# A change to a kernel

A Trainium2 kernel in Tile. Each change is traced through the code before it is run; then its result is given, and at the end why.

## The inputs

From the reference program:

~~~python
D_MODEL = 2048
BATCH = 1
SEQ = 256
DEPTH = 1
GRID_W = 64
CTX_LEN = 256
HEAD_DIM = 128
N_Q_HEADS = 16
N_KV_HEADS = 4
Q_PER_KV = N_Q_HEADS // N_KV_HEADS
WINDOW = 128
BLOCK = 128
ROPE_THETA = 10000.0
GLA_HEADS = 4
GLA_DK = D_MODEL // 2 // GLA_HEADS
GLA_DV = D_MODEL // GLA_HEADS
GLA_LOWRANK = 16
GLA_GATE_NORM = 16.0
GLA_CHUNK = 64
D_FF = 5632
CONV_W = 3
EPS = 1e-6
ATTN_WIDTH = N_Q_HEADS * HEAD_DIM
KV_WIDTH = N_KV_HEADS * HEAD_DIM
GLA_K_WIDTH = GLA_HEADS * GLA_DK
GLA_V_WIDTH = GLA_HEADS * GLA_DV
IN_SPLITS = (ATTN_WIDTH, KV_WIDTH, KV_WIDTH, GLA_K_WIDTH, GLA_K_WIDTH, GLA_V_WIDTH, GLA_V_WIDTH,
             GLA_LOWRANK, GLA_LOWRANK, D_MODEL, D_MODEL)
IN_WIDTH = sum(IN_SPLITS)
kernel_name = "hybrid_swa_gla_convffn_prefix_dit"
_drawn_inputs = setup_inputs
def setup_inputs(seed: int = 0) -> dict:
    key = jax.random.key(seed)
    ks = jax.random.split(key, 24)
    D, L = D_MODEL, DEPTH
    def nrm(k, shape, s):
        return jax.random.normal(k, shape, jnp.float32) * s
    return {
        "x": nrm(ks[0], (BATCH, SEQ, D), 1.0),
        "c": nrm(ks[1], (BATCH, D), 1.0),
        "ctx": nrm(ks[2], (BATCH, CTX_LEN, D), 1.0),
        "c_ctx": nrm(ks[3], (D,), 1.0),
        "w_mod": nrm(ks[4], (L, D, 6 * D), 0.5 * D ** -0.5),
        "b_mod": nrm(ks[5], (L, 6 * D), 0.02),
        "g_mix": 1.0 + nrm(ks[6], (L, D), 0.05),
        "w_in": nrm(ks[7], (L, D, IN_WIDTH), D ** -0.5),
        "q_norm": 1.0 + nrm(ks[8], (L, HEAD_DIM), 0.05),
        "k_norm": 1.0 + nrm(ks[9], (L, HEAD_DIM), 0.05),
        "attn_sink": nrm(ks[10], (L, N_Q_HEADS), 0.5),
        "w_gate_f": nrm(ks[11], (L, GLA_LOWRANK, GLA_K_WIDTH), GLA_LOWRANK ** -0.5),
        "b_gate_f": nrm(ks[12], (L, GLA_K_WIDTH), 0.1),
        "w_gate_b": nrm(ks[13], (L, GLA_LOWRANK, GLA_K_WIDTH), GLA_LOWRANK ** -0.5),
        "b_gate_b": nrm(ks[14], (L, GLA_K_WIDTH), 0.1),
        "gla_norm": 1.0 + nrm(ks[15], (L, GLA_DV), 0.05),
        "w_attn_o": nrm(ks[16], (L, ATTN_WIDTH, D), ATTN_WIDTH ** -0.5),
        "w_gla_o": nrm(ks[17], (L, GLA_V_WIDTH, D), GLA_V_WIDTH ** -0.5),
        "w_out": nrm(ks[18], (L, D, D), D ** -0.5),
        "g_ffn": 1.0 + nrm(ks[19], (L, D), 0.05),
        "w_up": nrm(ks[20], (L, D, 2 * D_FF), D ** -0.5),
        "conv_w": nrm(ks[21], (L, CONV_W, 2 * D_FF), CONV_W ** -0.5),
        "conv_b": nrm(ks[22], (L, 2 * D_FF), 0.02),
        "w_down": nrm(ks[23], (L, D_FF, D), D_FF ** -0.5),
    }
def setup_inputs(seed=0):
    import zlib
    import numpy as np
    out = dict(_drawn_inputs(seed))
    spreads = {}
    factors = {'b_mod': 2.771,
     'g_mix': 4.929,
     'q_norm': 8.0,
     'k_norm': 8.0,
     'attn_sink': 8.0,
     'w_gate_f': 3.885,
     'b_gate_f': 8.0,
     'w_gate_b': 4.315,
     'b_gate_b': 8.0,
     'gla_norm': 8.0,
     'g_ffn': 3.663,
     'conv_b': 8.0}
    for name, (base, spread) in spreads.items():
        noise = np.random.default_rng([zlib.crc32(name.encode()), seed]).standard_normal(out[name].shape)
        drawn = base * np.exp(spread * noise) if base else spread * noise
        out[name] = __import__('jax').numpy.asarray(drawn.astype(out[name].dtype))
    for name, factor in factors.items():
        out[name] = (out[name] * factor).astype(out[name].dtype)
    return out
~~~

## The kernel

This version passes the check below. Parts that the changes do not touch are left out, as marked.

~~~python
from contextlib import ExitStack
import numpy as np
import concourse.bass as bass
import concourse.tile as tile
from concourse import mybir
F32 = mybir.dt.float32
F32R = mybir.dt.float32r
U8 = mybir.dt.uint8
AF = mybir.ActivationFunctionType
ALU = mybir.AluOpType
AX = mybir.AxisListType
PSUM = bass.MemoryType.PSUM
P = 128
D = 2048
T = 256
KT = D // P
HD = 128
GRID_W = 64
EPS = 1e-6
NEG = -3.0e38
QA, KA, VA, QB, KB, VB, RB = 0, 2048, 2560, 3072, 4096, 5120, 7168
LR, GA, GB = 9216, 9248, 11296
NCOL = 128 + 4 * 88 + 16
MODB = [(0, 1), (1, 1)] + [(t, 2) for t in range(2, 16, 2)]
DFF = 5632
SCALE = HD ** -0.5
def layer_kernel(ctx, tc, A, out):
    nc = tc.nc
    V, S, G, PE = nc.vector, nc.scalar, nc.gpsimd, nc.tensor
    pool = lambda *a, **k: ctx.enter_context(tc.tile_pool(*a, **k))
    cst = pool(name="cst", bufs=1)
    big = pool(name="big", bufs=16)
    wr = pool(name="wr", bufs=7)
    wh = pool(name="wh", bufs=3)
    f2 = pool(name="f2", bufs=1)
    sm = pool(name="sm", bufs=4)
    dram = pool(name="dram", bufs=1, space=bass.MemoryType.DRAM)
    acc = pool(name="acc", bufs=4, space=PSUM)
    ps = pool(name="ps", bufs=1, space=PSUM)
    w_in = A["w_in"][0]
    w_mod = A["w_mod"][0]
    F2_BUFS = {"fa": 4, "fb": 4, "fc": 6, "mod": 2}
    def M(name, shape, dt=F32):
        return big.tile(shape, dt, name=name, tag="M")
    def W2(tag, name, shape, dt=F32):
        return f2.tile(shape, dt, name=name, tag=tag, bufs=F2_BUFS[tag])
    def bank(name, shape=(P, 512), side=False):
        return ps.tile(list(shape), F32, name=name, tag="side" if side else "main", bufs=3 if side else 1)
    def split(hi, lo, src):
        S.activation(hi, src, AF.Copy)
        V.tensor_tensor(lo, src, hi.bitcast(F32), op=ALU.subtract)
    last, pin = [None], [None]
    def mm(*a, **k):
        last[0] = PE.matmul(*a, **k).ins
    def after(i):
        if pin[0] is not None:
            tc.add_manual_dep(i.ins, pin[0].name, mybir.DependencyInfo(
                mybir.DependencyClass.NoSync, mybir.DependencyReason.DATA), reason="place among the products")
        return i
    def mm_b(*a, **k):
        return after(PE.matmul(*a, **k))
    def turn_b(*a):
        return after(PE.transpose(*a))
    chain = [None]
    def load(dst, src):
        d = nc.sync.dma_start(dst, src).ins
        if chain and chain[-1] is None:
            chain[:] = [d]
        elif chain:
            tc.add_manual_dep(d, chain[-1].name, mybir.DependencyInfo(
                mybir.DependencyClass.NoSync, mybir.DependencyReason.DATA), reason="order of loads")
            chain[:] = [d]
        return d
    cT = sm.tile([P, KT, 2], F32, name="cT", tag="t128", bufs=2)
    nc.scalar.dma_start(cT, A["k_cT"])
    sel = cst.tile([P, 34], F32, name="sel")
    nc.scalar.dma_start(sel, A["k_sel"])
    cols = cst.tile([P, NCOL], F32, name="cols")
    nc.scalar.dma_start(cols, A["k_cols"])
    ident = cst.tile([P, P], F32, name="ident")
    G.dma_start(ident, A["k_ident"])
    ones = cst.tile([P, P], F32, name="ones")
    V.memset(ones, 1.0)
    cS = W2("fb", "cS", [P, KT, 32])
    V.memset(cS, 0.0)
    ccol = cst.tile([P, KT], F32, name="ccol")
    silu_c = S.activation(cS[:, :, 0:2], cT, AF.Silu)
    with tc.issue_after(silu_c.ins):
        S.preload_act_table_set("natural_log_exp_and_others")
    V.tensor_copy(ccol, cS[:, :, 0])
    bmod, gmix, gffn = cols[:, 0:96], cols[:, 96:112], cols[:, 112:128]
    cw0, cw1, cw2, cb = (cols[:, 128 + 88 * i:216 + 88 * i] for i in range(4))
    nbg = cols[:, 480:496]
    bsc1 = cst.tile([P, KT], F32, name="bsc1")
    V.tensor_scalar(bsc1, bmod[:, 16:32], 1.0, None, op0=ALU.add)
    bg_steps = []
    bg_rate = [0.0, 0.0]
    beside = []
    later = []
    def defer(n, fn):
        later.append([n, fn])
    def flush():
        while later:
            later.pop(0)[1]()
    def tick():
        pin[0] = last[0]
        for e in later:
            e[0] -= 1
        due = [e for e in later if e[0] < 0]
        later[:] = [e for e in later if e[0] >= 0]
        for e in due:
            e[1]()
        if beside:
            beside[2] += beside[1]
            while beside[2] >= 1.0:
                beside[2] -= 1.0
                next(beside[0], None)
        bg_rate[1] += bg_rate[0]
        while bg_rate[1] >= 1.0 and bg_steps:
            bg_rate[1] -= 1.0
            bg_steps.pop(0)()
        pin[0] = None
    def wload(src):
        n = src.shape[0] // P
        raw = wr.tile([P, 2, 512], F32, name="raw", tag="raw")
        load(raw[:, 0:n, :], src.rearrange("(c p) d -> p c d", p=P))
        return raw
    def wsplit(src):
        raw = wload(src)
        with tc.high_priority():
            hi = wh.tile([P, 2, 512], F32R, name="whi", tag="whi")
            lo = wh.tile([P, 2, 512], F32R, name="wlo", tag="wlo")
            n = src.shape[0] // P
            split(hi[:, 0:n, :], lo[:, 0:n, :], raw[:, 0:n, :])
        return hi, lo
    def proj_nat(w, r0, c0, kts, lhs, evac, get=wsplit):
        banks = [acc.tile([P, 512], F32, name="acc", tag="acc") for _ in lhs]
        for k0 in kts[::2]:
            tick()
            nk = min(2, kts[-1] + 1 - k0)
            hi, lo = get(w[r0 + k0 * P:r0 + (k0 + nk) * P, c0:c0 + 512])
            for i, l in enumerate(lhs):
                for k in range(nk):
                    kt = k0 + k
                    ahi, alo = l(kt)
                    mm(banks[i], ahi, hi[:, k, :], start=(kt == kts[0]), stop=False)
                    mm(banks[i], alo, hi[:, k, :], start=False, stop=False)
            for i, l in enumerate(lhs):
                for k in range(nk):
                    kt = k0 + k
                    mm(banks[i], l(kt)[0], lo[:, k, :], start=False, stop=(kt == kts[-1]))
        for i in range(len(lhs)):
            evac(i, banks[i])
    def proj_T(w, c0, kts, rhs, evac, get=wsplit):
        n = len(rhs)
        per = 2 // n
        banks = [acc.tile([P, 512], F32, name="acc", tag="acc") for _ in range(4 // per)]
        for k0 in kts[::2]:
            tick()
            nk = min(2, kts[-1] + 1 - k0)
            hi, lo = get(w[k0 * P:(k0 + nk) * P, c0:c0 + 512])
            for part in range(2):
                for f in range(4):
                    for k in range(nk):
                        kt = k0 + k
                        w_ = (lo if part else hi)[:, k, f * P:(f + 1) * P]
                        for i, r in enumerate(rhs):
                            b = (f % per) if n == 1 else i
                            o = banks[f // per][:, b * T:(b + 1) * T]
                            ahi, alo = r(kt)
                            mm(o, w_, ahi, start=(kt == kts[0] and b == 0 and part == 0),
                                      stop=(kt == kts[-1] and part == 1), skip_group_check=True)
                            if part == 0:
                                mm(o, w_, alo, start=False, stop=False, skip_group_check=True)
        for i in range(len(banks)):
            evac(i, banks[i])
    def proj_pair(w, c0, kts, pair, banks, evac):
        for k0 in kts[::2]:
            tick()
            nk = min(2, kts[-1] + 1 - k0)
            hi, lo = wsplit(w[k0 * P:(k0 + nk) * P, c0:c0 + 512])
            for f in range(4):
                for k in range(nk):
                    mm(banks[f], hi[:, k, f * P:(f + 1) * P], pair(k0 + k),
                              start=(k0 + k == kts[0]), stop=False, skip_group_check=True)
            for f in range(4):
                for k in range(nk):
                    mm(banks[f][:, 0:T], lo[:, k, f * P:(f + 1) * P], pair(k0 + k)[:, 0, :],
                              start=False, stop=(k0 + k == kts[-1]), skip_group_check=True)
        for f in range(4):
            evac(f, banks[f])
    ALL = list(range(KT))
    def mod_both(b):
        t0, n = MODB[b]
        w = 2 * n * P
        nk = 2048 // w
        src = A[f"k_wm{b}"]
        raws, a = [], []
        def get(i):
            raw = M("mraw", [P, nk, w])
            load(raw, src[i].rearrange("p (k w) -> p k w", k=nk))
            raws.append(raw)
        def step(i):
            if i == 0:
                a.append(bank(f"pm{b}", (P, w), side=True))
            for k in range(nk):
                kt = i * nk + k
                q = 32 * (kt % 4)
                PE.matmul(a[0][q:q + 32, :], cS[:, kt, :], raws[i][:, k, :], start=(kt < 4), stop=(kt >= 12))
            if i == 16 // nk - 1:
                tr = W2("fb", "mtr", [P, w])
                V.tensor_copy(tr, a[0])
                pc = bank(f"pcol{b}", (P, 2, n, 2))
                for part in range(2):
                    for j in range(n):
                        PE.matmul(pc[:, part, j, :], tr[:, (part * n + j) * P:(part * n + j + 1) * P], sel[:, 0:2],
                                  start=True, stop=True)
                for part, dst, add in ((0, shift1, bmod), (1, scale1, bsc1)):
                    d = dst[:, :, t0:t0 + n]
                    V.tensor_tensor(d, pc[:, part].rearrange("p n s -> p s n"),
                                    add[:, t0:t0 + n].unsqueeze(1).to_broadcast([P, 2, n]), op=ALU.add)
                d = scale1[:, :, t0:t0 + n]
                V.tensor_tensor(d, d, gmix[:, t0:t0 + n].unsqueeze(1).to_broadcast([P, 2, n]), op=ALU.mult)
        n_ = 16 // nk
        return [lambda i=i: get(i) for i in range(n_)], [lambda i=i: step(i) for i in range(n_)]
    def mod_latent(parts, put=lambda fn: defer(3, fn)):
        seq = [(part, dst, j, k0) for part, dst in parts for j in range(4) for k0 in range(0, KT, 2)]
        raws, a = {}, []
        def get(i):
            if i < len(seq) and i not in raws:
                part, _, j, k0 = seq[i]
                c0 = part * D + j * 512
                raws[i] = wload(w_mod[k0 * P:k0 * P + 256, c0:c0 + 512])
        def step(i):
            part, dst, j, k0 = seq[i]
            get(i)
            get(i + 1)
            if k0 == 0:
                a[:] = [W2("mod", "macc", [P, 512])]
            raw = raws[i]
            for k in range(2):
                kt = k0 + k
                if kt == 0:
                    V.tensor_scalar(a[0], raw[:, 0, :], ccol[:, 0:1], None, op0=ALU.mult)
                else:
                    V.scalar_tensor_tensor(a[0], raw[:, k, :], ccol[:, kt:kt + 1], a[0],
                                           op0=ALU.mult, op1=ALU.add)
            if k0 == KT - 2:
                tr = W2("mod", "mtr", [P, 16, 32])
                V.transpose(tr.rearrange("p a c -> p (a c)"), a[0])
                rs = sm.tile([P, 16], F32, name="mrs", tag="mrs", bufs=2)
                V.tensor_reduce(rs, tr, op=ALU.add, axis=AX.X)
                def out():
                    pc = bank("pcl", (32, 16))
                    mm_b(pc, sel[:, 0:32], rs, start=True, stop=True)
                    pv = pc.rearrange("p (a b) -> p b a", b=4)
                    d = dst[:, 4 * j:4 * j + 4]
                    for b4 in range(4):
                        V.tensor_copy(d[32 * b4:32 * b4 + 32, :], pv[:, b4, :])
                    b0 = part * 16 + j * 4
                    V.tensor_tensor(d, d, bmod[:, b0:b0 + 4], op=ALU.add)
                put(out)
        return [lambda i=i: step(i) for i in range(len(seq))]
    def rows_from_cols(name, col):
        pt = bank("pt_" + name, (KT, P), side=True)
        turn_b(pt, col, ident)
        row = sm.tile([KT, P], F32, name="row", tag="t128", bufs=2)
        S.activation(row, pt, AF.Copy)
        d = dram.tile([KT, P], F32, name="d" + name)
        G.dma_start(d, row)
        r = M(name, [P, D])
        G.dma_start(r, d.rearrange("k p -> (k p)").partition_broadcast(P))
        return r
    shift1 = cst.tile([P, 2, KT], F32, name="shift1")
    scale1 = cst.tile([P, 2, KT], F32, name="scale1")
    shift2 = cst.tile([P, KT], F32, name="shift2")
    scale2 = cst.tile([P, KT], F32, name="scale2")
    gcol1 = cst.tile([P, KT], F32, name="gcol1")
    gcol2 = cst.tile([P, KT], F32, name="gcol2")
    def rms_scale(ss, n, shape):
        v = sm.tile(shape, F32, name="msq", tag="msq")
        r = sm.tile(shape, F32, name="rstd", tag="rstd")
        t = sm.tile(shape, F32, name="newt", tag="newt")
        V.tensor_scalar(v, ss, 1.0 / n, EPS, op0=ALU.mult, op1=ALU.add)
        S.activation(r, v, AF.Ln)
        S.activation(r, r, AF.Exp, scale=-0.5)
        V.tensor_tensor(t, r, r, op=ALU.mult)
        V.tensor_tensor(t, t, v, op=ALU.mult)
        V.tensor_scalar(t, t, -0.5, 1.5, op0=ALU.mult, op1=ALU.add)
        V.tensor_tensor(r, r, t, op=ALU.mult)
        return r
    def token_rows(tag, name, cols):
        pr = bank("pr", (P, T), side=True)
        for t in range(2):
            dg = sm.tile([P, P], F32, name="dg", tag="t128", bufs=2)
            V.tensor_scalar(dg, ident, cols[:, t:t + 1], None, op0=ALU.mult)
            PE.matmul(pr[:, t * P:(t + 1) * P], ones[:, 0:P], dg, start=True, stop=True)
        r = W2(tag, name, [P, T])
        S.activation(r, pr, AF.Copy)
        return r
    groups = [(0, 1), (1, 1), (2, 2), (4, 4), (8, 4), (12, 4)]
    xr, rrow1 = [], []
    def load_tokens(s):
        ps_ = bank("pss", (P, T), side=True)
        src = A["k_cxT" if s else "k_xT"]
        for h in range(2):
            x_ = M(f"xr{s}{h}", [P, 8, T])
            load(x_, src[h])
            xr.append(x_)
            sq = M("sq", [P, 8, T])
            for g in range(2):
                k4 = slice(4 * g, 4 * g + 4)
                if g:
                    V.tensor_tensor(sq[:, k4, :], x_[:, k4, :], x_[:, k4, :], op=ALU.mult)
                else:
                    S.activation(sq[:, k4, :], x_[:, k4, :], AF.Square)
                for k in range(4 * g, 4 * g + 4):
                    PE.matmul(ps_, ones[:, 0:P], sq[:, k, :], start=(h == 0 and k == 0), stop=(h == 1 and k == 7))
        vt = W2("fb", "vt", [P, 2, T])
        v, t = vt[:, 0, :], vt[:, 1, :]
        r = W2("fa", f"rrow{s}", [P, T])
        V.tensor_scalar(v, ps_, 1.0 / D, EPS, op0=ALU.mult, op1=ALU.add)
        S.activation(r, v, AF.Ln)
        S.activation(r, r, AF.Exp, scale=-0.5)
        V.tensor_tensor(t, r, r, op=ALU.mult)
        V.tensor_tensor(t, t, v, op=ALU.mult)
        V.tensor_scalar(t, t, -0.5, 1.5, op0=ALU.mult, op1=ALU.add)
        V.tensor_tensor(r, r, t, op=ALU.mult)
        rrow1.append(r)
    def h_tok(s, t):
        return lambda kt: (hh[s][kt // 8][:, kt % 8, t * P:(t + 1) * P],
                           hl[s][kt // 8][:, kt % 8, t * P:(t + 1) * P])
    def h_all(s):
        return lambda kt: (hh[s][kt // 8][:, kt % 8, :], hl[s][kt // 8][:, kt % 8, :])
    h_x = [h_tok(0, 0), h_tok(0, 1)]
    h_xc = h_x + [h_tok(1, 0), h_tok(1, 1)]
    def affine_split(hi, lo, xk, row, scale, shift):
        V.scalar_tensor_tensor(xk, xk, scale, row, op0=ALU.mult, op1=ALU.mult)
        S.activation(hi, xk, AF.Identity, bias=shift)
        V.scalar_tensor_tensor(lo, xk, shift, hi.bitcast(F32), op0=ALU.add, op1=ALU.subtract)
    def affine_group(s, t0, n):
        for kt in range(t0, t0 + n):
            if kt % 8 == 0:
                hh[s].append(M(f"h{s}{kt // 8}hi", [P, 8, T], F32R))
                hl[s].append(M(f"h{s}{kt // 8}lo", [P, 8, T], F32R))
            xk = xr[2 * s + kt // 8][:, kt % 8, :]
            affine_split(hh[s][kt // 8][:, kt % 8, :], hl[s][kt // 8][:, kt % 8, :], xk, rrow1[s],
                         scale1[:, s, kt:kt + 1], shift1[:, s, kt:kt + 1])
    def add_to(dst, first):
        def evac(i, b):
            if first:
                S.activation(dst(i), b, AF.Copy)
            else:
                V.tensor_tensor(dst(i), dst(i), b, op=ALU.add)
        return evac
    hh, hl = [[], []], [[], []]
    mods = [mod_both(b) for b in range(len(MODB))]
    of_group = [[b for b, (t, _) in enumerate(MODB) if t0 <= t < t0 + n] for t0, n in groups]
    def mods_of(g):
        return [f for b in of_group[g] for gs in zip(*mods[b]) for f in gs]
    for gi, (t0, n) in enumerate(groups):
        kts = ALL[t0:t0 + n]
        if gi == 0:
            load_tokens(0)
            for f in mods_of(0):
                f()
        while bg_steps:
            bg_steps.pop(0)()
        if gi + 1 < len(groups):
            bg_steps.extend(mods_of(gi + 1))
            ticks = 6 if gi == 0 else 4 * ((n + 1) // 2)
            bg_rate[:] = [1.3 * len(bg_steps) / ticks + 0.01, 0.0]
        affine_group(0, t0, n)
        if gi == 0:
            qb0 = [W2("fc", "qb0", [P, 512]) for _ in range(4)]
        for j in range(2):
            proj_T(w_in, QB + j * 512, kts, [h_all(0)], add_to(lambda i, j=j: qb0[2 * j + i], gi == 0))
        if gi == 0:
            kbt = M("kb0", [P, 4, 512])
            vb0 = M("vb0", [P, 4, 512])
            kept = {}
            def once(key):
                def get(src):
                    if key not in kept:
                        kept[key] = wsplit(src)
                    return kept[key]
                return get
            for s in range(2):
                if s:
                    load_tokens(1)
                    affine_group(1, t0, n)
                def k_evac(i, b, s=s):
                    S.activation(kbt[:, 2 * i:2 * i + 2, s * T:(s + 1) * T], b.rearrange("p (f t) -> p f t", f=2),
                                 AF.Copy)
                proj_T(w_in, KB, kts, [h_all(s)], k_evac, once("k"))
                proj_nat(w_in, 0, VB, kts, h_xc[2 * s:2 * s + 2],
                         add_to(lambda i, s=s: vb0[:, 2 * s + i, :], True), once("v"))
        else:
            affine_group(1, t0, n)
            proj_T(w_in, KB, kts, [h_all(0), h_all(1)], add_to(lambda i: kbt[:, i, :], False))
            proj_nat(w_in, 0, VB, kts, h_xc, add_to(lambda i: vb0[:, i, :], False))
    chain.clear()
    V.tensor_scalar(nbg, nbg, -1.0, None, op0=ALU.mult)
    lmask = cst.tile([P, 7, P], U8, name="lmask")
    lm = M("lm", [P, 7, P])
    G.dma_start(lm, A["k_lmask"])
    V.tensor_copy(lmask, lm)
    wtm = M("wtm", [P, 1024])
    for j in range(4):
        G.dma_start(wtm[32 * j:32 * j + 16, :], A["w_gate_f"][0])
        G.dma_start(wtm[32 * j + 16:32 * j + 32, :], A["w_gate_b"][0])
    wgl = M("wgl", [P, 2048], F32R)
    wg = wgl[:, 0:1024]
    lr = wgl[:, 1024:2048].rearrange("p (d t) -> p d t", d=2)
    S.activation(wg, wtm, AF.Copy)
    V.tensor_tensor(wg[64:P, :], wtm[64:P, :], wg[64:P, :].bitcast(F32), op=ALU.subtract)
    wlr = W2("fb", "wlr", [P, KT, 32])
    G.dma_start(wlr, A["k_wlr"])
    pl = bank("plr")
    for k4 in range(4):
        for s in range(2):
            for part in (hh, hl):
                for k in range(4):
                    kt = 4 * k4 + k
                    PE.matmul(pl[32 * k:32 * k + 32, s * T:(s + 1) * T], wlr[:, kt, :],
                              part[s][kt // 8][:, kt % 8, :].bitcast(F32),
                              start=(k4 == 0 and s == 0 and part is hh),
                              stop=(k4 == 3 and part is hl), skip_group_check=True)
    lrp = W2("fb", "lrp", [P, 512])
    S.activation(lrp, pl, AF.Copy)
    pl = bank("plr2")
    for j in range(4):
        PE.matmul(pl[32 * j:32 * j + 32, :], sel[:, 0:32], lrp, start=True, stop=True)
    for d in range(2):
        mk = sel[:, 32 + d:33 + d]
# ... lines 436 to 440 left out
    ssg = sm.tile([P, 4, 2], F32, name="ssg", bufs=1)
    og = []
    def q_evac(half):
        def eq(i, b):
            S.activation(qbt[:, half * 4 + 2 * i:half * 4 + 2 * i + 2, :],
                         b.rearrange("p (f t) -> p f t", f=2), AF.Copy, scale=1.0 / 16)
        return eq
    def gla_A(h, kb, qb, res):
# ... lines 449 to 451 left out
        R = M("segs", [P, 4, 2, T])
        PF, SB, SX, PX = (R[:, i] for i in range(4))
        G.memset(R[:, 2:4], 0.0)
        gc = []
        for d in range(2):
            g_ = W2("fc", "gc", [P, 2, T])
            for dt in range(2):
                f = 2 * h + dt
                pz = bank("pz", side=True)
                mm_b(pz, wg[:, f * P:(f + 1) * P], lr[:, d, :], start=True, stop=True)
                b = nbg[:, d * 8 + f:d * 8 + f + 1]
                e = W2("fb", "ge", [P, 512])
# ... lines 464 to 466 left out
                S.activation(e, e, AF.Exp, scale=-1.0)
                S.activation(e, e, AF.Ln, bias=ones[:, 0:1])
                V.tensor_tensor((PF if d == 0 else SB)[:, dt, :], mn[:, 0:T], e[:, 0:T], op=ALU.add)
                G.tensor_tensor(g_[:, dt, :], mn[:, T:2 * T], e[:, T:2 * T], op=ALU.add)
            gc.append(g_)
            yield
        at = sm.tile([P, 2, P], F32, name="at", tag="at", bufs=1)
        pa = bank("pa", (P, 2, P), side=True)
        for t in range(2):
            for dt in range(2):
                mm_b(pa[:, t, :], k_[:, dt, t * P:(t + 1) * P], q_[:, dt, t * P:(t + 1) * P],
                          start=(dt == 0), stop=(dt == 1))
        V.tensor_scalar(at, pa, 2.0, None, op0=ALU.mult)
        def halves(x, m):
            v = x.rearrange("p d (n two h) -> p (d n) two h", two=2, h=m)
            return v[:, :, 0, :], v[:, :, 1, :]
        def products(lv, q2, k2):
            pa = bank("pa", (P, 2, P), side=True)
            for t in range(2):
                tq = t if lv < 7 else 1 - t
                for dt in range(2):
                    mm_b(pa[:, t, :], k2[:, dt, t * P:(t + 1) * P],
                              q2[:, dt, tq * P:(tq + 1) * P], start=(dt == 0), stop=(dt == 1))
            if lv < 7:
                V.copy_predicated(at, lmask[:, lv:lv + 1, :].to_broadcast([P, 2, P]), pa)
            else:
                split(ats[0][:, 0], ats[0][:, 1], at)
                split(ats[1][:, 0], ats[1][:, 1], pa)
        ats = [W2("fc", "ats", [P, 2, 2, P], F32R) for _ in range(2)]
        for lv in range(8):
            m = 1 << lv
# ... lines 498 to 525 left out
        q3 = W2("fa", "q3", [P, 2, T])
        for dst, e in ((q2, PF), (q3, SB)):
            S.activation(dst, e, AF.Exp, scale=-1.0 / 16)
            V.tensor_tensor(dst, dst, q_, op=ALU.mult)
        kf = W2("fa", "kf", [P, 2, T])
        kg = W2("fa", "kg", [P, 2, T])
        tot = sm.tile([P, 2], F32, name="tot", tag="tot", bufs=2)
        one = ones[:, 0:1].to_broadcast([P, T])
        for dt in range(2):
            V.tensor_tensor_scan(kf[:, dt, :], one, gc[0][:, dt, :], 0.0, op0=ALU.mult, op1=ALU.add)
            V.memset(kg[:, dt, 0:1], 0.0)
            V.tensor_tensor_scan(kg[:, dt, 1:T], ones[:, 0:1].to_broadcast([P, T - 1]), gc[1][:, dt, 0:T - 1], 0.0,
                                 op0=ALU.mult, op1=ALU.add)
        V.tensor_scalar(tot, kf[:, :, T - 1], -1.0 / 16, None, op0=ALU.mult)
        for dt in range(2):
            S.activation(kf[:, dt, :], kf[:, dt, :], AF.Exp, scale=1.0 / 16, bias=tot[:, dt:dt + 1])
        S.activation(kg, kg, AF.Exp, scale=-1.0 / 16)
        V.tensor_tensor(kf, kf, kc, op=ALU.mult)
        V.tensor_tensor(kg, kg, kc, op=ALU.mult)
        yield
        yield
        pa = bank("pa", (P, 2, T), side=True)
        for t in range(2):
            for i, (kk, qq) in enumerate(((kf, q2), (kg, q3))):
                for dt in range(2):
                    mm_b(pa[:, t, :], kk[:, dt, t * P:(t + 1) * P], qq[:, dt, :],
                              start=(i == 0 and dt == 0), stop=(i == 1 and dt == 1))
        atc = [W2("fc", "atc", [P, 2, T], F32R) for _ in range(2)]
        split(atc[0], atc[1], pa)
        res.extend((ats, atc))
    def gla_o(h, a, vh, vl):
        ats, atc = a
        if h % 2 == 0:
            og.append(M(f"og{h}", [P, 2, 2, 512]))
        for t in range(2):
            po = bank("po", side=True)
            n = 0
            for s in range(4):
                if s < 2:
                    i = 0 if s == t else 1
                    ah, al = ats[i][:, 0, s, :], ats[i][:, 1, s, :]
                else:
                    ah = atc[0][:, s - 2, t * P:(t + 1) * P]
                    al = atc[1][:, s - 2, t * P:(t + 1) * P]
                for x_, y_ in ((ah, vh), (ah, vl), (al, vh)):
                    mm_b(po, x_, y_[:, s, :], start=(n == 0), stop=(n == 11))
                    n += 1
            S.activation(og[h // 2][:, h % 2, t, :], po, AF.Copy)
            junk = W2("fb", "junk", [P, 512])
            S.activation(junk, po, AF.Square, accum_out=ssg[:, h, t:t + 1])
    def v_block(c0, name):
        vh, vl = M(name + "h", [P, 4, 512], F32R), M(name + "l", [P, 4, 512], F32R)
        proj_nat(w_in, 0, c0, ALL, h_xc, lambda i, b: split(vh[:, i, :], vl[:, i, :], b))
        return vh, vl
    bg_steps.extend(mod_latent(((3, shift2), (4, scale2), (2, gcol1))))
    bg_rate[:] = [0.3, 0.0]
    qbt = M("qb", [P, 8, T])
    for i in range(4):
        q_evac(i // 2)(i % 2, qb0[i])
    def with_gla(h, kb, block):
        res = []
        beside[:] = [gla_A(h, kb, qbt, res), 1.65, 0.0]
        v = block()
        for _ in beside[0]:
            pass
        beside.clear()
        return res, v
    def kb_block():
        kb = M("kb1", [P, 4, 512])
        proj_T(w_in, KB + 512, ALL, [h_all(0), h_all(1)], lambda i, b: S.activation(kb[:, i, :], b, AF.Copy))
        return kb
    a, kb1 = with_gla(0, kbt, kb_block)
    v = M("v0h", [P, 4, 512], F32R), M("v0l", [P, 4, 512], F32R)
    for i in range(4):
        split(v[0][:, i, :], v[1][:, i, :], vb0[:, i, :])
    gla_o(0, a, *v)
    for h in (1, 2, 3):
        a, v = with_gla(h, kb1 if h > 1 else kbt, lambda h=h: v_block(VB + h * 512, f"v{h}"))
        gla_o(h, a, *v)
    att = M("att", [P, 2048])
# ... lines 606 to 608 left out
    G.dma_start(amask, A["k_amask"])
    rope = W2("fc", "rope", [P, 2, 2, P])
    G.dma_start(rope, A["k_rope"])
    norms = W2("fb", "norms", [P, 2, P])
    G.dma_start(norms[:, 0, :], A["q_norm"][0].partition_broadcast(P))
    G.dma_start(norms[:, 1, :], A["k_norm"][0].partition_broadcast(P))
    sink = cst.tile([P, 16], F32, name="sink")
# ... lines 616 to 622 left out
    def norm_rope(b, r, t, tag):
        y = W2(tag, "y", [P, 4, P])
        S.activation(y, b.rearrange("p (h d) -> p h d", h=4), AF.Copy)
        sq = W2("fc", "sq", [P, 512])
        S.activation(sq, y.rearrange("p h d -> p (h d)"), AF.Square)
        s4 = sm.tile([P, 4], F32, name="s4", tag="s4")
        V.tensor_reduce(s4, sq.rearrange("p (h d) -> p h d", h=4), op=ALU.add, axis=AX.X)
        r4 = rms_scale(s4, HD, [P, 4])
        V.tensor_tensor(y, y, r4.unsqueeze(2).to_broadcast([P, 4, P]), op=ALU.mult)
        z = sq.rearrange("p (h d) -> p h d", h=4)
        if r is None:
            V.tensor_tensor(z, y, norms[:, 1:2, :].to_broadcast([P, 4, P]), op=ALU.mult)
            return z
# ... lines 636 to 639 left out
        V.tensor_tensor(z, z, y, op=ALU.add)
        return z
    kTh, kTl = M("kTh", [P, 4, 512], F32R), M("kTl", [P, 4, 512], F32R)
    def ka_evac(i, b):
        z = norm_rope(b, rk if i < 2 else None, i % 2, "fa")
        def turn():
            pt = bank("ptk", (P, 4, P))
            for h in range(4):
                turn_b(pt[:, h, :], z[:, h, :], ident)
            split(kTh[:, :, i * P:(i + 1) * P], kTl[:, :, i * P:(i + 1) * P], pt)
        defer(2 + i, turn)
    bg_rate[0] = 1.6
    proj_nat(w_in, 0, KA, ALL, h_xc, ka_evac)
    vah, val = v_block(VA, "va")
    oh, ol = [], []
    def qa_block(g):
        qT = M("qT", [P, 2, 4, T], F32R)
        def evac(t, b):
            z = norm_rope(b, rq, t, "fc")
            def turn():
                pt = bank("ptq", (P, 4, P))
                for h in range(4):
                    turn_b(pt[:, h, :], z[:, h, :], ident)
                split(qT[:, 0, :, t * P:(t + 1) * P], qT[:, 1, :, t * P:(t + 1) * P], pt)
            defer(2 + t, turn)
        proj_nat(w_in, 0, QA + g * 512, ALL, h_x, evac)
        return qT
    def attend(g, qT):
        if g % 2 == 0:
            oh.append(M(f"oh{g}", [P, 8, T], F32R))
            ol.append(M(f"ol{g}", [P, 8, T], F32R))
        for t in range(2):
            mx = sm.tile([P, 4], F32, name="mx", tag="mx")
            es = sm.tile([P, 4], F32, name="es", tag="es")
            ds_ = sm.tile([P, 4], F32, name="ds", tag="ds")
            sc = []
            for h in range(4):
                qh, ql = (qT[:, i, h, t * P:(t + 1) * P] for i in range(2))
                pS = bank("pS", side=True)
                mm_b(pS, qh, kTh[:, g, :], start=True, stop=False)
                mm_b(pS, qh, kTl[:, g, :], start=False, stop=False)
# ... lines 681 to 720 left out
    def ga_block():
        proj_nat(w_in, 0, GA, ALL, h_x, lambda t, b: S.activation(m1[0][t], b, AF.Copy))
# ... lines 723 to 725 left out
        for _ in beside[0]:
# ... lines 727 to 733 left out
    gl = [M(f"gl{i}", [P, 8, T], F32R) for i in range(2)]
    def to_T(src, hi, lo, j, t):
        pt = bank("pto", (P, 4, P), side=True)
        for k in range(4):
            turn_b(pt[:, k, :], src[:, k * P:(k + 1) * P], ident)
        q4 = slice((j % 2) * 4, (j % 2) * 4 + 4)
        split(hi[j // 2][:, q4, t * P:(t + 1) * P], lo[j // 2][:, q4, t * P:(t + 1) * P], pt)
    for j in range(4):
        def rb_evac(t, b, j=j):
            o_ = og[j // 2][:, j % 2, t, :]
            s_ = W2("fc", "sr", [P, 512])
            S.activation(s_, b, AF.Silu)
            V.scalar_tensor_tensor(o_, o_, rg[:, j, t:t + 1], glan, op0=ALU.mult, op1=ALU.mult)
            V.tensor_tensor(s_, s_, o_, op=ALU.mult)
            defer(3 + t, lambda: to_T(s_, gh, gl, j, t))
        proj_nat(w_in, 0, RB + j * 512, ALL, h_x, rb_evac)
    def tok(hi, lo, t):
        return lambda kt: (hi[kt // 8][:, kt % 8, t * P:(t + 1) * P],
                           lo[kt // 8][:, kt % 8, t * P:(t + 1) * P])
# ... lines 753 to 761 left out
        def at_evac(t, b, a1=a1, j=j):
            if j == 0:
                S.activation(a1[t], a1[t], AF.Sigmoid)
            V.tensor_tensor(a1[t], b, a1[t], op=ALU.mult)
# ... lines 766 to 768 left out
        def mg_evac(t, b, j=j, a1=a1, a2=a2):
            V.tensor_tensor(a2[t], b, a2[t], op=ALU.mult)
            V.tensor_tensor(a2[t], a2[t], a1[t], op=ALU.add)
            defer(3 + t, lambda: to_T(a2[t], mh, ml, j, t))
# ... lines 773 to 782 left out
    ss1 = sm.tile([P, 2, 4], F32, name="ss1", bufs=1)
# ... lines 784 to 790 left out
            def turn():
                pt = bank("ptx1", (P, 4, P), side=True)
                for k in range(4):
                    turn_b(pt[:, k, :], x1[t][:, j * 512 + k * P:j * 512 + (k + 1) * P], ident)
                dst = x1T[j // 2][:, (j % 2) * 4:(j % 2) * 4 + 4, t * P:(t + 1) * P]
                S.activation(dst, pt, AF.Copy)
# ... lines 797 to 799 left out
    s1 = sm.tile([P, 2], F32, name="s1", bufs=1)
    V.tensor_reduce(s1, ss1, op=ALU.add, axis=AX.X)
    r1 = rms_scale(s1, D, [P, 2])
    V.scalar_tensor_tensor(scale2, scale2, 1.0, gffn, op0=ALU.add, op1=ALU.mult)
    rrow = token_rows("fb", "rrow", r1)
    h2 = [M(f"h2{i}", [P, 4, 2, T], F32R) for i in range(4)]
    for kt in range(KT):
        xk = x1T[kt // 8][:, kt % 8, :]
        affine_split(h2[kt // 4][:, kt % 4, 0, :], h2[kt // 4][:, kt % 4, 1, :], xk, rrow,
                     scale2[:, kt:kt + 1], shift2[:, kt:kt + 1])
    sums = []
    bg_steps.extend(mod_latent([(5, gcol2)], sums.append))
    bg_rate[:] = [0.36, 0.0]
    def up_banks(side):
        if side == 0:
            while sums:
                defer(3, sums.pop(0))
            return [acc.tile([P, 512], F32, name="acc", tag="acc") for _ in range(4)]
        return [bank("accs", side=(f > 0)) for f in range(4)]
# ... lines 819 to 856 left out
            def dn_evac(t, b, j=j, half=half, gate2=gate2):
                js = slice(j * 512, (j + 1) * 512)
                y = W2("fc", "yd", [P, 512])
                V.tensor_tensor(y, b, gate2[:, js], op=ALU.mult)
                if half == 0:
                    V.tensor_tensor(x1[t][:, js], x1[t][:, js], y, op=ALU.add)
                else:
                    V.tensor_tensor(y, x1[t][:, js], y, op=ALU.add)
                    nc.sync.dma_start(out[0, t * P:(t + 1) * P, js], y)
# ... lines 866 to 902 left out
    for b, (t0, n) in enumerate(MODB):
# ... lines 904 to 908 left out
_INS = ["x", "w_mod", "w_in", "q_norm", "k_norm", "attn_sink",
        "w_gate_f", "w_gate_b", "gla_norm", "w_attn_o", "w_gla_o", "w_out",
        "w_up", "w_down"]
def kernel(**inputs):
# ... lines 913 to 920 left out
    for name, v in data.items():
        a = np.ascontiguousarray(v)
        arrays[f"in_{name}"] = a
        aps[name] = nc.dram_tensor(f"in_{name}", a.shape, mybir.dt.from_np(a.dtype), kind="ExternalInput").ap()
    out = nc.dram_tensor("out_0", (1, T, D), F32, kind="ExternalOutput").ap()
# ... lines 926 to 931 left out
~~~

## The check

Each version is built for the chip and then run in the instruction-level simulator with its race detector on. The run must end, and the outputs must be finite and agree with the reference within bounds. A version can fail by a data race, a semaphore race, a deadlock, NaN or inf, wrong values, a read of memory that it has not written, or a refusal by the build. The simulator fills memory that was never written with NaN and refuses most reads of bytes that still belong to an earlier tile. Tile gives a tile its slot at its first write; tiles of one tag take their slots in the order in which the code first writes them, while other ready work may be reordered; a deadlock over slots is found when the kernel is built. The race detector takes semaphore waits and drains, with what follows from them, as order. Queue order serves between TensorE's matmuls and transposes, except in the row-tile case below; on another engine it does not order a compute instruction's write after an earlier compute instruction's read, whatever the distance. It also counts as data races, when nothing orders them, two engines on one PSUM bank and 32-partition quadrant, reads included; two matmuls from different row tiles of one tiling mode into one bank and quadrant; and two Pool instructions in which different Q7 cores both read or both write the same 16 partitions, the cores being counted from each operand's start partition. A wait on an engine's compute instruction covers its earlier compute instructions. Most reads of SBUF or PSUM bytes last written under another tensor's name are refused, padding included.

## Change 1, to the kernel above

~~~diff
--- before.py
+++ after.py
@@ -18,6 +18,7 @@
 GRID_W = 64
 EPS = 1e-6
 NEG = -3.0e38
+ORDERED = (mybir.EngineType.PE, mybir.EngineType.DVE, mybir.EngineType.Activation)
 QA, KA, VA, QB, KB, VB, RB = 0, 2048, 2560, 3072, 4096, 5120, 7168
 LR, GA, GB = 9216, 9248, 11296
 NCOL = 128 + 4 * 88 + 16
@@ -61,6 +62,16 @@
         return after(PE.matmul(*a, **k))
     def turn_b(*a):
         return after(PE.transpose(*a))
+    def here():
+        return len(nc.cur_bb.bb.instructions)
+    def in_order(start):
+        before = {}
+        for i in nc.cur_bb.bb.instructions[start:]:
+            if i.engine in ORDERED:
+                if i.engine in before:
+                    tc.add_manual_dep(i, before[i.engine].name, mybir.DependencyInfo(
+                        mybir.DependencyClass.NoSync, mybir.DependencyReason.DATA), reason="order of the program")
+                before[i.engine] = i
     chain = [None]
     def load(dst, src):
         d = nc.sync.dma_start(dst, src).ins
@@ -76,23 +87,17 @@
     sel = cst.tile([P, 34], F32, name="sel")
     nc.scalar.dma_start(sel, A["k_sel"])
     cols = cst.tile([P, NCOL], F32, name="cols")
-    nc.scalar.dma_start(cols, A["k_cols"])
+    nc.scalar.dma_start(cols[:, 0:112], A["k_cols"][:, 0:112])
+    G.dma_start(cols[:, 112:NCOL], A["k_cols"][:, 112:NCOL])
     ident = cst.tile([P, P], F32, name="ident")
     G.dma_start(ident, A["k_ident"])
     ones = cst.tile([P, P], F32, name="ones")
-    V.memset(ones, 1.0)
     cS = W2("fb", "cS", [P, KT, 32])
-    V.memset(cS, 0.0)
     ccol = cst.tile([P, KT], F32, name="ccol")
-    silu_c = S.activation(cS[:, :, 0:2], cT, AF.Silu)
-    with tc.issue_after(silu_c.ins):
-        S.preload_act_table_set("natural_log_exp_and_others")
-    V.tensor_copy(ccol, cS[:, :, 0])
     bmod, gmix, gffn = cols[:, 0:96], cols[:, 96:112], cols[:, 112:128]
     cw0, cw1, cw2, cb = (cols[:, 128 + 88 * i:216 + 88 * i] for i in range(4))
     nbg = cols[:, 480:496]
     bsc1 = cst.tile([P, KT], F32, name="bsc1")
-    V.tensor_scalar(bsc1, bmod[:, 16:32], 1.0, None, op0=ALU.add)
     bg_steps = []
     bg_rate = [0.0, 0.0]
     beside = []
@@ -125,8 +130,8 @@
         raw = wr.tile([P, 2, 512], F32, name="raw", tag="raw")
         load(raw[:, 0:n, :], src.rearrange("(c p) d -> p c d", p=P))
         return raw
-    def wsplit(src):
-        raw = wload(src)
+    def wsplit(src, raw=None):
+        raw = raw or wload(src)
         with tc.high_priority():
             hi = wh.tile([P, 2, 512], F32R, name="whi", tag="whi")
             lo = wh.tile([P, 2, 512], F32R, name="wlo", tag="wlo")
@@ -301,21 +306,22 @@
     groups = [(0, 1), (1, 1), (2, 2), (4, 4), (8, 4), (12, 4)]
     xr, rrow1 = [], []
     def load_tokens(s):
+        for h in range(2):
+            xr.append(M(f"xr{s}{h}", [P, 8, T]))
+            load(xr[-1], A["k_cxT" if s else "k_xT"][h])
+    def token_sums(s):
         ps_ = bank("pss", (P, T), side=True)
-        src = A["k_cxT" if s else "k_xT"]
         for h in range(2):
-            x_ = M(f"xr{s}{h}", [P, 8, T])
-            load(x_, src[h])
-            xr.append(x_)
-            sq = M("sq", [P, 8, T])
-            for g in range(2):
-                k4 = slice(4 * g, 4 * g + 4)
-                if g:
-                    V.tensor_tensor(sq[:, k4, :], x_[:, k4, :], x_[:, k4, :], op=ALU.mult)
-                else:
-                    S.activation(sq[:, k4, :], x_[:, k4, :], AF.Square)
-                for k in range(4 * g, 4 * g + 4):
-                    PE.matmul(ps_, ones[:, 0:P], sq[:, k, :], start=(h == 0 and k == 0), stop=(h == 1 and k == 7))
+            x_ = xr[2 * s + h]
+            sa = wr.tile([P, 4, T], F32, name="sqa", tag="raw")
+            sb = wr.tile([P, 4, T], F32, name="sqb", tag="raw")
+            S.activation(sa, x_[:, 0:4, :], AF.Square)
+            V.tensor_tensor(sb, x_[:, 4:8, :], x_[:, 4:8, :], op=ALU.mult)
+            V.tensor_tensor(sb, sb, sa, op=ALU.add)
+            for k in range(4):
+                PE.matmul(ps_, ones[:, 0:P], sb[:, k, :], start=(h == 0 and k == 0), stop=(h == 1 and k == 3))
+        return ps_
+    def token_factors(s, ps_):
         vt = W2("fb", "vt", [P, 2, T])
         v, t = vt[:, 0, :], vt[:, 1, :]
         r = W2("fa", f"rrow{s}", [P, T])
@@ -338,18 +344,22 @@
         V.scalar_tensor_tensor(xk, xk, scale, row, op0=ALU.mult, op1=ALU.mult)
         S.activation(hi, xk, AF.Identity, bias=shift)
         V.scalar_tensor_tensor(lo, xk, shift, hi.bitcast(F32), op0=ALU.add, op1=ALU.subtract)
-    def affine_group(s, t0, n):
+    def affine_group(ss, t0, n):
         for kt in range(t0, t0 + n):
-            if kt % 8 == 0:
-                hh[s].append(M(f"h{s}{kt // 8}hi", [P, 8, T], F32R))
-                hl[s].append(M(f"h{s}{kt // 8}lo", [P, 8, T], F32R))
-            xk = xr[2 * s + kt // 8][:, kt % 8, :]
-            affine_split(hh[s][kt // 8][:, kt % 8, :], hl[s][kt // 8][:, kt % 8, :], xk, rrow1[s],
-                         scale1[:, s, kt:kt + 1], shift1[:, s, kt:kt + 1])
+            for s in ss:
+                if kt % 8 == 0:
+                    hh[s].append(M(f"h{s}{kt // 8}hi", [P, 8, T], F32R))
+                    hl[s].append(M(f"h{s}{kt // 8}lo", [P, 8, T], F32R))
+                xk = xr[2 * s + kt // 8][:, kt % 8, :]
+                affine_split(hh[s][kt // 8][:, kt % 8, :], hl[s][kt // 8][:, kt % 8, :], xk, rrow1[s],
+                             scale1[:, s, kt:kt + 1], shift1[:, s, kt:kt + 1])
     def add_to(dst, first):
         def evac(i, b):
             if first:
-                S.activation(dst(i), b, AF.Copy)
+                if i % 2:
+                    V.tensor_copy(dst(i), b)
+                else:
+                    S.activation(dst(i), b, AF.Copy)
             else:
                 V.tensor_tensor(dst(i), dst(i), b, op=ALU.add)
         return evac
@@ -358,47 +368,86 @@
     of_group = [[b for b, (t, _) in enumerate(MODB) if t0 <= t < t0 + n] for t0, n in groups]
     def mods_of(g):
         return [f for b in of_group[g] for gs in zip(*mods[b]) for f in gs]
+    qb0 = [W2("fc", "qb0", [P, 512]) for _ in range(4)]
+    kbt = M("kb0", [P, 4, 512])
+    vb0 = M("vb0", [P, 4, 512])
+    def sources(t0, n):
+        return [w_in[t0 * P:(t0 + n) * P, c0:c0 + 512] for c0 in (QB, QB + 512, KB, VB)]
+    opened = here()
+    V.memset(ones, 1.0)
+    V.memset(cS, 0.0)
+    silu_c = S.activation(cS[:, :, 0:2], cT, AF.Silu)
+    with tc.issue_after(silu_c.ins):
+        S.preload_act_table_set("natural_log_exp_and_others")
+    load_tokens(0)
+    load_tokens(1)
+    for f in mods[0][0]:
+        f()
+    raw0 = [(src, wload(src)) for src in sources(0, 1)]
+    for f in mods[1][0]:
+        f()
+    raw1 = [(src, wload(src)) for src in sources(1, 1)[:2]]
+    sums = [token_sums(s) for s in range(2)]
+    for s in range(2):
+        token_factors(s, sums[s])
+    V.tensor_copy(ccol, cS[:, :, 0])
+    V.tensor_scalar(bsc1, bmod[:, 16:32], 1.0, None, op0=ALU.add)
+    for f in mods[0][1]:
+        f()
+    ready = []
+    def next_split(raws):
+        src, raw = raws.pop(0)
+        ready.append(wsplit(src, raw))
+    def take(_):
+        return ready.pop(0)
+    first, more = True, []
+    for gi in range(2):
+        kts = [gi]
+        if gi == 0:
+            next_split(raw0)
+        affine_group((0, 1), gi, 1)
+        if gi == 0:
+            next_split(raw0)
+            next_split(raw0)
+        raws = (raw0 + raw1 + more) if gi == 0 else raws
+        for j in range(2):
+            proj_T(w_in, QB + j * 512, kts, [h_all(0)], add_to(lambda i, j=j: qb0[2 * j + i], gi == 0), take)
+            if raws:
+                next_split(raws)
+        if gi == 0:
+            raws += [(src, wload(src)) for src in sources(1, 1)[2:]]
+        else:
+            mods[2][0].pop(0)()
+        proj_T(w_in, KB, kts, [h_all(0), h_all(1)], add_to(lambda i: kbt[:, i, :], gi == 0), take)
+        if raws:
+            next_split(raws)
+        if gi == 0:
+            for f in mods[1][1]:
+                f()
+        proj_nat(w_in, 0, VB, kts, h_xc, add_to(lambda i: vb0[:, i, :], gi == 0), take)
+        if raws:
+            next_split(raws)
+    in_order(opened)
     for gi, (t0, n) in enumerate(groups):
+        if gi < 2:
+            continue
         kts = ALL[t0:t0 + n]
-        if gi == 0:
-            load_tokens(0)
-            for f in mods_of(0):
+        if gi == 2:
+            for f in mods[2][0]:
                 f()
+            bg_steps.extend(mods[2][1])
         while bg_steps:
             bg_steps.pop(0)()
         if gi + 1 < len(groups):
             bg_steps.extend(mods_of(gi + 1))
-            ticks = 6 if gi == 0 else 4 * ((n + 1) // 2)
+            ticks = 4 * ((n + 1) // 2)
             bg_rate[:] = [1.3 * len(bg_steps) / ticks + 0.01, 0.0]
-        affine_group(0, t0, n)
-        if gi == 0:
-            qb0 = [W2("fc", "qb0", [P, 512]) for _ in range(4)]
+        affine_group((0,), t0, n)
         for j in range(2):
-            proj_T(w_in, QB + j * 512, kts, [h_all(0)], add_to(lambda i, j=j: qb0[2 * j + i], gi == 0))
-        if gi == 0:
-            kbt = M("kb0", [P, 4, 512])
-            vb0 = M("vb0", [P, 4, 512])
-            kept = {}
-            def once(key):
-                def get(src):
-                    if key not in kept:
-                        kept[key] = wsplit(src)
-                    return kept[key]
-                return get
-            for s in range(2):
-                if s:
-                    load_tokens(1)
-                    affine_group(1, t0, n)
-                def k_evac(i, b, s=s):
-                    S.activation(kbt[:, 2 * i:2 * i + 2, s * T:(s + 1) * T], b.rearrange("p (f t) -> p f t", f=2),
-                                 AF.Copy)
-                proj_T(w_in, KB, kts, [h_all(s)], k_evac, once("k"))
-                proj_nat(w_in, 0, VB, kts, h_xc[2 * s:2 * s + 2],
-                         add_to(lambda i, s=s: vb0[:, 2 * s + i, :], True), once("v"))
-        else:
-            affine_group(1, t0, n)
-            proj_T(w_in, KB, kts, [h_all(0), h_all(1)], add_to(lambda i: kbt[:, i, :], False))
-            proj_nat(w_in, 0, VB, kts, h_xc, add_to(lambda i: vb0[:, i, :], False))
+            proj_T(w_in, QB + j * 512, kts, [h_all(0)], add_to(lambda i, j=j: qb0[2 * j + i], False))
+        affine_group((1,), t0, n)
+        proj_T(w_in, KB, kts, [h_all(0), h_all(1)], add_to(lambda i: kbt[:, i, :], False))
+        proj_nat(w_in, 0, VB, kts, h_xc, add_to(lambda i: vb0[:, i, :], False))
     chain.clear()
     V.tensor_scalar(nbg, nbg, -1.0, None, op0=ALU.mult)
     lmask = cst.tile([P, 7, P], U8, name="lmask")
~~~

### Trace

1. The hunks, in order.
 - `ORDERED` names the PE, DVE and Activation engines.
 - `here` and `in_order(start)` take the instructions traced since `start` and add a NoSync edge from each to the previous one on its engine.
 - The load of `cols` is cut into columns 0:112 (scalar queue) and 112:496 (gpsimd queue). The memsets, the Silu, the `ccol` copy and the `bsc1` add move down.
 - `wsplit` takes an optional `raw`.
 - `load_tokens` now only loads. `token_sums` writes `sqa` and `sqb`, [P, 4, T] in pool `wr`, tag "raw", and sums into a "side" bank. `token_factors` does the rest.
 - `affine_group` takes a list of streams.
 - `add_to` alternates VectorE and ScalarE on the first evacuation.
 - Groups 0 and 1 become straight code with loads issued early (`raw0`, `raw1`), a list `ready`, and `in_order(opened)` at the end. The loop runs from group 2.

2. The split load of `cols`. Columns 0:112 and 112:496 cover `NCOL` = 128 + 352 + 16 = 496 exactly, without overlap. `bmod` (0:96) and `gmix` (96:112) lie in the first part; `gffn`, `cw0` to `cb` and `nbg` lie in the second. Each view is written under the name `cols` before use, and Tile derives the waits. Closed.

3. The moved initial instructions. `ones` and `cS` are memset before their readers in `token_sums` and `step`. The Silu overwrites `cS[:, :, 0:2]` after the memset. `ccol` is read only by `mod_latent` and `bsc1` only by `step`; both are written before `mods[0][1]` is called. Closed.

4. Are the split weights taken in the order they are wanted? The list `ready` starts with three splits from `raw0`: QB, QB+512, KB. Then `raws` = [VB of row block 0, QB and QB+512 of row block 1]. Each of the four projections in group 0 takes one, and each is followed by one split. The two loads appended before KB's projection bring in KB and VB of row block 1. Splits reach 3 + 4 = 7 in group 0, and the eighth comes after the first projection of group 1. Takes are 4 + 4 = 8, in the order QB, QB+512, KB, VB each time. With `kts = [gi]`, `nk` is 1, matching the `hi[:, 0:n, :]` written with n = 1. The "whi" tag has 3 slots, and each fourth split follows a projection that consumed the oldest. Closed.

5. The modulation pieces. Group 1 runs `mods[2][0].pop(0)()`, the first of four gets (w = 512, nk = 4). Group 2 runs the remaining three and queues the four steps, which are drained before `affine_group`. `mods_of(3)` follows at the usual place. `raws[i]` inside `mod_both` is appended in order. Closed.

6. PSUM slots. Tag "side" has three: two `pss` and `pm0`; `pm1` comes after `pss` of stream 0 is read by `token_factors`. "main" has one, for `pcol0`, released by its VectorE reads. The four `acc` banks turn over per projection. Each `pss` receives 8 matmuls, start at the first and stop at the last; `sb` holds the square of planes 4 to 7 plus planes 0 to 3, so the sum over 16 planes is kept. Closed.

7. The "fb" tag has four slots: `cS`, `vt` for each stream, and `mtr`. A later `mtr` waits for `vt` of stream 0, whose readers precede it. The M tag has 16: four `xr`, four `mraw`, four hi/lo tiles, `kb0` and `vb0` make 14, and the next `mraw` makes 15. Closed.

8. The "raw" tag. The declaration is `wr = pool(name="wr", bufs=7)`, not altered. Size: [P, 2, 512] fp32 is 4 KiB per partition, and [P, 4, T] is also 4 KiB, so there are seven equal slots. First writes in code order:
 - `raw0`: four loads, from `sources(0, 1)`: slots 1 to 4.
 - `raw1`: `sources(1, 1)[:2]`: slots 5 and 6.
 - `token_sums(0)`, h = 0: `S.activation(sa, ...)` takes slot 7.
 - then `V.tensor_tensor(sb, x_[:, 4:8, :], ...)` is the eighth first write.

9. Which release can give `sb` its slot? `sa` itself cannot: `V.tensor_tensor(sb, sb, sa, op=ALU.add)` reads it after `sb` is first written. The six loaded tiles are read only in `split`, by `S.activation(hi, src, AF.Copy)` and `V.tensor_tensor(lo, src, hi.bitcast(F32), ...)`. The earliest is `next_split(raw0)` at `gi == 0`, after both `token_sums`, both `token_factors` and `mods[0][1]`. No earlier call touches them.

10. May that first split run ahead of `sb`? By data alone it could: it needs only `raw0[0]` and a slot each of "whi" and "wlo", and it sits under `tc.high_priority()`. But `in_order(opened)` walks all instructions from `opened`, which precedes the memset of `ones`. Every DVE instruction gets `tc.add_manual_dep(i, before[i.engine].name, ...)`, the same argument order as in `load`, where the later instruction depends on the earlier. So the DVE subtraction in the first split stands behind the DVE write of `sb`. Priority cannot override an edge.

11. The cycle: the write of `sb` waits for a slot; the first slot free would be that of `raw0[0]`; its release waits for the DVE subtraction of the split; that waits, through the chain of DVE instructions, for the write of `sb`. Could `sqa` and `sqb` take slots before the loads of `raw1`? Tiles of one tag are first written in code order, and both lists of loads are traced before `token_sums`, so they cannot. The count is eight live tiles against seven slots on every schedule.

12. Remaining places, briefly. The ScalarE and VectorE evacuations in `add_to` handle different banks and whole [P, 512] outputs, legal from PSUM to SBUF. `affine_group((0, 1), ...)` creates hi and lo only at kt = 0 and 8, as before. `raw or wload(src)` depends on the truth value of a tile, which the printed lines do not show; the verdict does not rest on it.

13. Weighing. Values, waits and PSUM use close. The "raw" tag does not: with the program order fixed on DVE, the eighth tile needs a slot that only a later DVE instruction can free. This is found at the build, before any simulated instruction, and holds on every schedule. The only doubt is whether `nc.cur_bb.bb.instructions` holds the traced instructions, so that the edges exist. The forecast is a deadlock over slots.

Verdict before the run: it deadlocks (chance of passing: 9 in 100).

### Result

The version deadlocked.

~~~text
DeadlockException: Deadlock detected!
Tile sqb_140 (needed by I-142, InstTensorTensor from kernel.py::319) is waiting for a slot of tag 'raw' of pool 'wr' (bufs=7); all of that tag's slots are held by raw_122, raw_124, raw_126, raw_128, raw_134, raw_136, sqa_139.
If the tiles on a line above must be live at the same time, raise bufs= for their tag or give some of them another tag.
  line 975, in kernel: with tile.TileContext(nc) as tc:
~~~

## Trying a fix

Steps 8 to 11 found this: raw_122 to raw_128 are `raw0`, raw_134 and raw_136 are `raw1`, and with sqa_139 they hold all seven slots that sqb_140 needs. The `raw1` loads must be traced after `token_sums`, whose squares free their own slots.

~~~diff
--- before.py
+++ after.py
@@ -387,6 +387,6 @@
     for f in mods[1][0]:
         f()
+    sums = [token_sums(s) for s in range(2)]
     raw1 = [(src, wload(src)) for src in sources(1, 1)[:2]]
-    sums = [token_sums(s) for s in range(2)]
     for s in range(2):
         token_factors(s, sums[s])
~~~

Four `raw0` tiles leave three slots for the squares; each `sqa`, `sqb` pair ends with its addition and matmuls, all earlier than the next pair needs both slots. The two `raw1` tiles then make six live, and splits free slots before the last two loads. No space is added and the load chain keeps its order. What remains is a second fault, in another tag or in values, that the build stop hid. Chance of passing: 83 in 100.

The patched version passed the check.

The run confirms that the order of the "raw" tiles was the fault and that the two swapped lines suffice for the check; the patched version was not run on a chip. The patch cures the fault for the check. It gives up part of the early prefetch: the `raw1` loads, and the loads chained behind them, now wait for slots that squares release. Squares under tag "M", as before the change, would be another place, untested.

## Why change 1 failed

The deciding rule is stated with the check: a tile gets its slot at its first write, and tiles of one tag are first written in code order. A full tag therefore needs a holder whose last use can run before the next first write. Before the change the squares were `M("sq", ...)` tiles, "raw" held only loaded weights, each read by its own split or by the VectorE products of `mod_latent`, and no edges fixed the DVE order.

On a chip. The build stops while the instructions are being ordered, so no program exists and nothing reaches a chip.

The trace in hindsight. Steps 8 to 11 decided it and hold. The other recounts hold: 7 splits in group 0 and 8 takes in all, 14 tiles of tag "M" before the next `mraw`, 8 matmuls into each `pss`, 4 KiB for either kind of "raw" tile. Step 6 is loose on the `acc` banks: with one stream, `proj_T` has `per` = 2 and takes two banks, so only the KB and VB projections here take all four. Nothing turned on it.

Step 13's doubt whether the edges of `in_order` exist is likely settled, since without them the first split could have run ahead and freed a slot. Step 12's doubt about `raw or wload(src)` is settled so far that the patched version, which keeps the line, passes. No deciding step rested on left-out lines; that `ccol` and `bsc1` have no other readers (step 3) cannot be checked there.

To carry over. When a change puts new tiles under an existing tag, prefetches into that tag and pins an engine to program order, list the tag's first writes in code order up to `bufs`. Then check, for each first write past those, that some holder's last use does not have to wait for that write, by data, by the order of first writes in a tag, for a slot of another tag or by the pinned order.
